# A change to a kernel

A Trainium2 kernel in Tile. Each change is traced through the code before it is run; then its result is given, and at the end why.

## The inputs

From the reference program:

~~~python
D_MODEL = 1024
BATCH = 1
SEQ = 128
DEPTH = 1
DEC_BATCH = 1
DEC_SEQ = 2048
PAST_LEN = 128
GRID_W = 64
MIX_WIDTH = D_MODEL
A_WIDTH = MIX_WIDTH // 2
B_WIDTH = MIX_WIDTH - A_WIDTH
HEAD_DIM = 64
A_HEADS = A_WIDTH // HEAD_DIM
DECAY_LORA = 64
ICLR_LORA = 64
IN_WIDTH = 4 * A_WIDTH + 4 * B_WIDTH
IN_SPLITS = tuple(int(s) for s in np.cumsum([A_WIDTH] * 4 + [B_WIDTH] * 3))
NORM_EPS = 1e-6
GN_EPS = 64e-5
kernel_name = "bidir_rwkv7_shortconv_hybrid_dit_step"
_drawn_inputs = setup_inputs
def setup_inputs(seed: int = 0) -> dict:
    key = jax.random.key(seed)
    ks = jax.random.split(key, 32)
    f32 = jnp.float32
    L = DEPTH
    def nrm(k, shape, s):
        return jax.random.normal(k, shape, f32) * s
    return {
        "x_prompt": nrm(ks[0], (BATCH, SEQ, D_MODEL), 1.0),
        "x_sample": nrm(ks[1], (DEC_BATCH, DEC_SEQ, D_MODEL), 1.0),
        "c": nrm(ks[2], (DEC_BATCH, D_MODEL), 1.0),
        "state_wkv": nrm(ks[3], (DEC_BATCH, DEPTH, 2, A_HEADS, HEAD_DIM, HEAD_DIM), 0.5),
        "c_ctx": nrm(ks[4], (D_MODEL,), 1.0),
        "w_ada": nrm(ks[5], (L, D_MODEL, 3 * D_MODEL), 0.5 * D_MODEL ** -0.5),
        "b_ada": nrm(ks[6], (L, 3 * D_MODEL), 0.02),
        "norm_g": 1.0 + nrm(ks[7], (L, D_MODEL), 0.02),
        "w_in": nrm(ks[8], (L, D_MODEL, IN_WIDTH), D_MODEL ** -0.5),
        "shift_mu": jax.random.uniform(ks[9], (L, 3, A_WIDTH), f32),
        "decay_w0": jax.random.uniform(ks[10], (L, 2, A_WIDTH), f32, -4.0, 1.0),
        "decay_down": nrm(ks[11], (L, 2, D_MODEL, DECAY_LORA), D_MODEL ** -0.5),
        "decay_up": nrm(ks[12], (L, 2, DECAY_LORA, A_WIDTH), 0.5 * DECAY_LORA ** -0.5),
        "iclr_bias": nrm(ks[13], (L, 2, A_WIDTH), 0.5),
        "iclr_down": nrm(ks[14], (L, 2, D_MODEL, ICLR_LORA), D_MODEL ** -0.5),
        "iclr_up": nrm(ks[15], (L, 2, ICLR_LORA, A_WIDTH), 0.5 * ICLR_LORA ** -0.5),
        "kk_scale": 0.85 + nrm(ks[16], (L, A_WIDTH), 0.05),
        "ka_scale": 1.0 + nrm(ks[17], (L, A_WIDTH), 0.05),
        "bonus_rk": nrm(ks[18], (L, A_WIDTH), 0.1),
        "gn_w": 1.0 + nrm(ks[19], (L, A_WIDTH), 0.02),
        "gn_b": nrm(ks[20], (L, A_WIDTH), 0.02),
        "conv_w": nrm(ks[21], (L, 3, B_WIDTH), 3.0 ** -0.5),
        "w_out": nrm(ks[22], (L, MIX_WIDTH, D_MODEL), MIX_WIDTH ** -0.5),
        "final_g": 1.0 + nrm(ks[23], (D_MODEL,), 0.02),
    }
def setup_inputs(seed=0):
    import zlib
    import numpy as np
    out = dict(_drawn_inputs(seed))
    spreads = {}
    factors = {'state_wkv': 8.0, 'gn_w': 8.0, 'gn_b': 8.0, 'final_g': 2.904}
    for name, (base, spread) in spreads.items():
        noise = np.random.default_rng([zlib.crc32(name.encode()), seed]).standard_normal(out[name].shape)
        drawn = base * np.exp(spread * noise) if base else spread * noise
        out[name] = __import__('jax').numpy.asarray(drawn.astype(out[name].dtype))
    for name, factor in factors.items():
        out[name] = (out[name] * factor).astype(out[name].dtype)
    return out
~~~

## The kernel

This version passes the check below. Parts that the changes do not touch are left out, as marked.

~~~python
import numpy as np
from contextlib import ExitStack
import concourse.bass as bass
from concourse import mybir
from concourse.masks import make_identity
F32 = mybir.dt.float32
F32R = mybir.dt.float32r
BF16 = mybir.dt.bfloat16
AF = mybir.ActivationFunctionType
ALU = mybir.AluOpType
PSUM = bass.MemoryType.PSUM
DRAM = bass.MemoryType.DRAM
# ... lines 13 to 32 left out
def phase1(K):
    nc, tc, A, S = K.nc, K.tc, K.A, K.S
    V, G, P, T = nc.vector, nc.gpsimd, nc.scalar, nc.tensor
# ... lines 36 to 47 left out
    nc.sync.dma_start(vec[:], A["vec"])
    ones = tp.tile([128, 128], F32, tag="pv", name="ones", bufs=1)
    nc.sync.dma_start(ones[:], A["cst"][:, 0:128])
# ... lines 51 to 62 left out
    def ts(o, i, s1, s2=None, o0=ALU.mult, o1=ALU.add, eng=V):
        if s2 is None:
# ... lines 65 to 79 left out
    def load_up():
        raw = ta_.tile([128, 2, 2, 512], F32, tag="x", name="upraw", bufs=1)
        for h in range(2):
            nc.sync.dma_start(raw[h * 64:h * 64 + 64], A["wup"].rearrange("n (d p) c -> p n d c", d=2))
# ... lines 84 to 91 left out
    def load_w(cb):
        w = wp.tile([128, 2, 8, 128], F32R, tag="w", name=f"w{cb}_{K.u()}", bufs=4)
# ... lines 94 to 96 left out
        raw = wp.tile([128, 8, 128], F32, tag="wr", name=f"wr{cb}_{K.u()}", bufs=2)
        nc.sync.dma_start(raw[:], A["win"][cb])
        P.copy(w[:, 0], raw[:])
# ... lines 100 to 103 left out
    def make_h(j, x):
        t0, n = BLK[j]
        xt, rt = x
# ... lines 107 to 109 left out
        for k in range(8):
            if k == 4:
                yield
            gs, sh = gsh[k // 4]
            for a, b, s in segs:
                c = slice(a, b)
                V.scalar_tensor_tensor(xt[:, k, c], xt[:, k, c], gs[:, k % 4, s:s + 1], rt[:, c], ALU.mult, ALU.mult)
                P.activation(hh[:, 0, k, c], xt[:, k, c], AF.Identity, bias=sh[:, k % 4, s:s + 1])
                V.scalar_tensor_tensor(hh[:, 1, k, c], xt[:, k, c], sh[:, k % 4, s:s + 1], hh[:, 0, k, c].bitcast(F32), ALU.add, ALU.subtract)
        yield
    def dense(w, hh, n, nm):
        ps = pmm.tile([128, 384], F32, tag="mm", name=f"mm{nm}_{K.u()}")
# ... lines 122 to 135 left out
    def load_x(j, pool=ta_, tag="x"):
        t0, n = BLK[j]
        xt = pool.tile([128, 8, 384], F32, tag=tag, name=f"x{j}")
        nc.sync.dma_start(xt[:, :, :n], A["xt"].rearrange("(k p) t -> p k t", p=128)[:, :, t0:t0 + n])
        return xt
    scp = cp.tile([128, 8, 32], F32, name="scp")
    G.memset(scp[:], 0.0)
    V.tensor_copy(scp[:, :, 0:2], sc[:])
    sel = cp.tile([128, 2], F32, name="sel")
    nc.sync.dma_start(sel[:], A["cst"][:, 512:514])
    def mod_rows(ps, wt, ks):
        for i, k in enumerate(ks):
            q = 32 * (k % 4)
            T.matmul(ps[q:q + 32, :], scp[:, k, :], wt[:, i, :], start=k < 4, stop=k >= 4)
    def parts_of(t_, n, nm, eng):
        hi = ta_.tile([128, 384], F32R, tag="hsh", name=f"hsh{nm}", bufs=1)
        lo = ta_.tile([128, 384], F32R, tag="vt", name=f"hsl{nm}", bufs=1)
        P.copy(hi[:, :n], t_[:, :n])
        eng.tensor_tensor(lo[:, :n], t_[:, :n], hi[:, :n].bitcast(F32), ALU.subtract)
        return hi, lo
    def part_sum(o, t_, n, nm, eng=G):
        hi, lo = parts_of(t_, n, nm, eng)
# ... lines 158 to 161 left out
    def norm(j, xt, eng=G):
# ... lines 163 to 165 left out
        for k in range(1, 8):
            sq = ta_.tile([128, 384], F32, tag="t", name=f"sqx{j}_{k}", bufs=2)
# ... lines 168 to 170 left out
        rt = ta_.tile([128, 384], F32, tag="kk", name=f"rt{j}", bufs=1)
        P.activation(rt[:, :n], ps[:, :n], AF.Sqrt, bias=eps[:], scale=1.0 / 1024)
        for c in range(0, n, 128):
            V.reciprocal(rt[:, c:c + 128], rt[:, c:c + 128])
        return xt, rt
# ... lines 176 to 181 left out
    def first_products(ws, ks):
        n = BLK[0][1]
        if ks[0] == 0:
            psf.extend(pmm.tile([128, 384], F32, tag="mm", name=f"mmf{i}_{K.u()}") for i in range(len(ws)))
# ... lines 186 to 188 left out
    for i, b in enumerate((0, 2, 1, 3)):
        pr = pmm.tile([128, 512], F32, tag="mm", name=f"psrow{b}")
        for k2 in range(2):
            wt = hsl[i][:, k2 * 4:k2 * 4 + 4] if i < 3 else hsl[k2 + 1][:, 8:12]
            nc.sync.dma_start(wt, A["wada"][b][:, k2 * 4:k2 * 4 + 4])
# ... lines 194 to 201 left out
        rows = tp.tile([128, 512], F32, tag="pv", name=f"modrow{b}", bufs=1)
        V.tensor_copy(rows[:], pr[:])
# ... lines 204 to 206 left out
        for cb in range(4):
            T.matmul(psm[hf][:, b // 2 * 4 + cb, :], rows[:, cb * 128:(cb + 1) * 128], sel[:], start=True, stop=True)
        if b >= 2:
            gs = cp.tile([128, 4, 2], F32, name=f"gs{hf}")
            sh = cp.tile([128, 4, 2], F32, name=f"sh{hf}")
            ad = lambda v: vec[:, v + hf * 4:v + hf * 4 + 4].unsqueeze(2).broadcast_to((128, 4, 2))
            V.tensor_tensor(sh[:], psm[hf][:, 0:4, :], ad(V_BSH), ALU.add)
            V.tensor_tensor(gs[:], psm[hf][:, 4:8, :], ad(V_BSC), ALU.add)
            V.scalar_tensor_tensor(gs[:], gs[:], 1.0, ad(V_NG), ALU.add, ALU.mult)
            gsh.append((gs, sh))
        if i == 0:
            xb[0] = norm(0, x0, V)
        if i == 1:
            h0 = make_h(0, xb[0])
            next(h0)
            xb[1] = norm(1, x1, V)
            first_products(wlora, range(4))
    next(h0)
# ... lines 225 to 229 left out
    for t_ in rawl:
        G.memset(t_[:, :, 0:1], 0.0)
        G.memset(t_[:, :, 65:66], 0.0)
    for t_ in rawc:
        G.memset(t_[:, 0:1], 0.0)
        G.memset(t_[:, 129:130], 0.0)
    NPP = 1
    pp = [[ca.tile([128, 6, 65], F32, name=f"pp{d}_{i}") for i in range(NPP)] for d in range(2)]
    for d in range(2):
        for t_ in pp[d]:
            G.memset(t_[:, :, 64 * d:64 * d + 1], 1.0)
    carry = cp.tile([128, 2, 3, 64], F32, name="vcarry")
    cnt = dict(raw=0, rawc=0, pp=0)
# ... lines 243 to 248 left out
    def shifted(ps, j, mi, g, nm, bufs=2):
# ... lines 250 to 253 left out
        P.copy(rp[:, :R, 1:65], ps[:, lo:n].rearrange("p (r c) -> p r c", c=64))
        q1 = tp.tile([128, 384], F32, tag="q1", name=f"q1{nm}_{K.u()}", bufs=2)
        P.activation(q1[:, :n], ps[:, :n], AF.Identity, scale=dcol(D_MU1 + mi * 4 + g))
        s = tp.tile([128, 384], F32, tag="sh", name=f"sh{nm}_{K.u()}", bufs=2)
        G.tensor_tensor(s[:, lo:n].rearrange("p (r c) -> p r c", c=64), rp[:, :R, 0:64], rp[:, :R, 2:66], ALU.add)
        if lo:
            rc = rot(rawc, "rawc")
            P.copy(rc[:, 1:129], ps[:, 0:128])
            V.tensor_tensor(s[:, 0:128], rc[:, 0:128], rc[:, 2:130], ALU.add)
        o = ta_.tile([128, 384], F32, tag=f"o{nm}", name=f"o{nm}_{K.u()}", bufs=bufs)
        V.scalar_tensor_tensor(o[:, :n], s[:, :n], dcol(D_MUH + mi * 4 + g), q1[:, :n], ALU.mult, ALU.add)
        return o
    def spill(name, g, j, t_, nm):
        t0, n = BLK[j]
        dst = S[f"ops{name[2]}"][OPS[name]] if name in OPS else S[name]
        nc.sync.dma_start(dst[g * 128:(g + 1) * 128, t0:t0 + n], t_[:, :n])
    def groupA(g, j, ws, hh, lw, pre):
        t0, n = BLK[j]
        nch = n // 64
        tl = lambda tag, b=1: (tp if tag == "sg" else ta_).tile([128, 384], F32, tag=tag, name=f"{tag}_{g}_{j}_{K.u()}", bufs=b)
# ... lines 274 to 278 left out
        pss = part_sum(onr, sq, n, f"s{g}_{j}")
# ... lines 280 to 288 left out
        for d in range(2):
            cs = slice(g * 128, g * 128 + 128)
            def lup(which):
                ps = pmm.tile([128, 384], F32, tag="mm", name=f"up{which}_{K.u()}")
# ... lines 293 to 331 left out
            kds.append(kd)
# ... lines 333 to 335 left out
        psb = part_sum(onr, bs, n, f"b{g}_{j}")
        vS = shifted(dense(wv, hh, n, "v"), j, 2, g, "v", 1)
        psv = pax.tile([128, 3, 128], F32, tag="ax", name=f"psv{g}_{j}")
        for i in range(n // 128):
            T.transpose(psv[:, i, :], vS[:, i * 128:(i + 1) * 128], idt[:])
        vt = ta_.tile([128, 3, 128], F32, tag="vt", name=f"vt{g}_{j}", bufs=1)
        c0 = 1 if lat_off(j) else 0
        if c0:
            P.copy(vt[:, 0], psv[:, 0])
        heads = lambda x: x[:, c0:n // 128].rearrange("p i (h c) -> p i h c", h=2)
        m = n // 128 - c0
        mn = ta_.tile([128, 3, 2], F32, tag="vmean", name=f"vmean{g}_{j}", bufs=1)
        V.tensor_reduce(mn[:, :m], heads(psv), mybir.AxisListType.X, ALU.add)
        V.scalar_tensor_tensor(heads(vt), mn[:, :m].unsqueeze(3).broadcast_to((128, m, 2, 64)), -1.0 / 64, heads(psv), ALU.mult, ALU.add)
        nc.sync.dma_start(S["vt"][t0:t0 + n, g * 128:(g + 1) * 128].rearrange("(a p) c -> p a c", p=128), vt[:, :n // 128])
        psg = dense(wg, hh, n, "g")
        tg = tl("sg", 2)
        P.activation(tg[:, :n], psg[:, :n], AF.Tanh, scale=0.5)
        sg = tg
        V.scalar_tensor_tensor(sg[:, :n], tg[:, :n], 1.0, psg[:, :n], ALU.add, ALU.mult)
        spill("sg", g, j, sg, "sg")
        q = tl("sp", 4)
        V.tensor_tensor(q[:, :n], psb[:, :n], vS[:, :n], ALU.mult)
        V.scalar_tensor_tensor(q[:, :n], q[:, :n], dcol(D_GBH + g), sg[:, :n], ALU.add, ALU.mult)
        spill("q", g, j, q, "q")
    def groupB(g, j, ws, hh):
# ... lines 362 to 364 left out
        tl = lambda tag, b=1: tp.tile([128, 384], F32, tag=tag, name=f"{tag}_{g}_{j}_{K.u()}", bufs=b)
# ... lines 366 to 369 left out
        P.copy(ct[:, :n], psc[:, :n])
# ... lines 371 to 379 left out
        else:
            pv = tp.tile([128, 8, 64], F32, tag="pv", name=f"pv{g}_{j}", bufs=1)
            V.tensor_tensor(pv[:, 2:2 + R, :], r3(ct[:, lo:n]), r3(psu[:, lo:n]), ALU.mult)
        psg = dense(wg, hh, n, "gb")
        tg = tl("sg", 2)
        P.activation(tg[:, :n], psg[:, :n], AF.Tanh, scale=0.5)
        sg = tg
        V.scalar_tensor_tensor(sg[:, :n], tg[:, :n], 1.0, psg[:, :n], ALU.add, ALU.mult)
# ... lines 388 to 394 left out
        if not vert:
# ... lines 396 to 399 left out
            V.tensor_tensor(o[:, :n], o[:, :n], sg[:, :n], ALU.mult)
# ... lines 401 to 403 left out
        bsv = tp.tile([128, 7, 64], F32, tag="bsv", name=f"bsv{g}_{j}", bufs=1)
        V.tensor_tensor(bsv[:, 1:1 + R, :], r3(sg[:, lo:n]), r3(psb[:, lo:n]), ALU.mult)
        if lo:
            V.tensor_tensor(o[:, 0:128], o[:, 0:128], sg[:, 0:128], ALU.mult)
            V.tensor_tensor(yb[:, 0:128], o[:, 0:128], psb[:, 0:128], ALU.mult)
            nc.sync.dma_start(S["mixT"][512 + g * 128:640 + g * 128, 0:128], yb[:, 0:128])
        gi = g - 2
        first = j == 0
        last = j == 5
        if first:
            V.memset(pv[:, 1, :], 0.0)
            r0 = 2
        else:
            cr = carry[:, gi]
# ... lines 418 to 422 left out
        ov = tp.tile([128, 7, 64], F32, tag="ob", name=f"ov{g}_{j}", bufs=1)
# ... lines 424 to 430 left out
        else:
            V.tensor_copy(carry[:, gi, 0:2, :], pv[:, R:R + 2, :])
            V.tensor_copy(carry[:, gi, 2, :], bsv[:, R, :])
# ... lines 434 to 436 left out
    def gate_rows():
        for b in range(2):
            pr = pmm.tile([128, 512], F32, tag="mm", name=f"psgr{b}")
            for k2 in range(4):
                wt = wp.tile([128, 2, 512], F32, tag="wr", name=f"wgate{b}{k2}", bufs=2)
                nc.sync.dma_start(wt[:], A["wada"][4 + b][:, k2 * 2:k2 * 2 + 2])
                mod_rows(pr, wt, (k2 * 2, k2 * 2 + 1))
                yield
            rows = tp.tile([128, 512], F32, tag="pv", name=f"gaterow{b}", bufs=1)
            P.copy(rows[:], pr[:])
            pg = pmm.tile([2, 512], F32, tag="mm", name=f"psgate{b}")
            T.matmul(pg[:], sel[:], rows[:], start=True, stop=True)
            gr = tp.tile([2, 512], F32, tag="pv", name=f"gate{b}", bufs=1)
            nc.sync.dma_start(gr[:], A["bgate"][:, b * 512:(b + 1) * 512].broadcast_to((2, 512)))
# ... lines 451 to 453 left out
    def run(gen):
        for _ in gen:
            pass
    def lora_down(j, wd, wi, pre):
        n = BLK[j][1]
        nm = j % 2
        lw = [ta_.tile([128, 384], F32R, tag=f"lw{i}_{nm}", name=f"lw{i}_{j}") for i in range(4)]
        for which, (w, fn) in enumerate(((wd, AF.Tanh), (wi, AF.Copy))):
            ps = pre[which] if pre else dense(w, hs[j], n, f"l{which}")
            f = ta_.tile([128, 384], F32, tag="sq", name=f"lf{which}_{j}", bufs=1)
            P.activation(f[:, :n], ps[:, :n], fn)
            for d in range(2):
                a, b = slice(d * 64, d * 64 + 64), slice(64 - d * 64, 128 - d * 64)
                t_ = lw[which * 2 + d]
                V.tensor_copy(t_[a, :n], f[a, :n])
                V.tensor_tensor(t_[b, :n], f[a, :n], t_[a, :n].bitcast(F32), ALU.subtract)
        return lw
    for t3, js in enumerate(THIRD):
# ... lines 472 to 474 left out
        for j in js:
            if j not in hs:
                if t3 == 0:
                    pre[0] = psf[2:]
                    ws = ws0 + [load_w(cb) for cb in (8, 12)]
                    nc.sync.dma_start(smask[:], A["cst"][:, 128:512])
# ... lines 481 to 484 left out
        for g in range(4):
            if t3 or g:
                ws = [load_w(cb + g) for cb in (4, 0, 8, 12)]
            for j in js:
                groupA(g, j, ws, hs[j], lws[j], pre.pop(j, None))
# ... lines 490 to 494 left out
        for g in range(4):
            ws = [load_w(cb + g) for cb in (20, 24, 28, 16)]
            for j in js:
                groupB(g, j, ws, hs[j])
                for _ in range(4 if t3 == 2 else 1):
                    next(early, None)
# ... lines 501 to 504 left out
        for _ in early:
# ... lines 506 to 508 left out
def layout(I):
# ... lines 510 to 516 left out
    wup = np.stack([f("decay_up")[0].reshape(128, 512), f("iclr_up")[0].reshape(128, 512)])
    wada = np.ascontiguousarray(f("w_ada")[0].reshape(8, 128, 6, 512).transpose(2, 1, 0, 3))
    b = f("b_ada")[0]
    rows = [f("shift_mu")[0].reshape(-1), f("decay_w0")[0].reshape(-1), f("iclr_bias")[0].reshape(-1), f("kk_scale")[0],
            f("ka_scale")[0], f("bonus_rk")[0], f("gn_w")[0], f("gn_b")[0], f("conv_w")[0].reshape(-1), f("norm_g")[0],
            b[:1024], b[1024:2048], f("c")[0], f("c_ctx")]
    vec = np.ascontiguousarray(np.concatenate(rows).reshape(NV, 128).T)
    cst = np.zeros((128, 519), np.float32)
    cst[:64, :64] = 1
    cst[64:, 64:128] = 1
    for s in range(2):
        cst[s::32, 512 + s] = 1
        cst[np.arange(128) // 32 % 2 == s, 514 + s] = 1
    odd = np.arange(128) // 16 % 2
    cst[:, 516], cst[:, 517], cst[:, 518] = 1 - odd, odd, odd - 1
    cst[:, 128:512] = (np.arange(384) % 64 != 0).astype(np.float32)
    return dict(x=x, xt=xt, win=win, wup=wup, wada=wada, vec=vec, cst=cst)
SCR = {}
for _d in range(2):
    SCR[f"ops{_d}"] = (4, 512, NT)
# ... lines 537 to 546 stand in the diff
    D = nc.sync.dma_start
    MF, MG, ME = (0, 1), (0, 1), (2, 3)
    B = Ctx()
    O = Ctx()
    O.scaled = None
    def setup_first():
        O.r0 = Pool(K, "p2r0", "right")
        O.rI = Pool(K, "p2rI", "right")
        O.r1 = Pool(K, "p2r1", "right")
        O.pm = Pool(K, "p2m", "right", 2, PSUM)
        B.msk = O.r0.tile([128, 4, 128], F32, name="msk")
        B.mkg = O.r0.tile([128, 2, 128], F32, name="mkg")
        for i, j in enumerate((0, 2, 4, 5)):
            D(B.msk[:, i], A["msk"][:, j, 0:128])
        for i, j in enumerate((1, 3)):
            D(B.mkg[:, i], A["msk"][:, j, 64:192])
        B.I2 = O.r0.tile([128, 64], F32, name="I2")
        D(B.I2[:], A["i2"])
        B.idt = O.r0.tile([128, 128], F32, name="idt2")
        D(B.idt[:], A["idt"])
        B.hm = O.r0.tile([128, 2], F32, name="hm")
        D(B.hm[:], A["cst"][:, 514:516])
        B.ph = O.r0.tile([128, 3], F32, name="ph")
        D(B.ph[:], A["cst"][:, 516:519])
        B.slots = []
        for i in range(2):
            new_slot(O.r0)
        B.rr = ring(O.r1, 2, [128, 5, 8, 64], "rr", presetR)
    def new_slot(pool):
        i = len(B.slots)
        B.slots.append([tuple(pool.tile([128, 8, w], F32, tag=f"{n}{i}{d}", name=f"{n}{i}{d}", bufs=1) for n, w in (("F", 128), ("GA", 128), ("Q", 64))) for d in range(2)])
    def spare(i, name, dt):
        tags = ["F10", "GA10", "F11", "GA11", "F00", "F01", "GA00", "GA01"]
        if i >= 8:
            return O.rI.tile([128, 1024], dt, tag="ab", name=name, bufs=2)
        return O.r0.tile([128, 1024], dt, tag=tags[i], name=name, bufs=1)
    def setup_rest():
        O.l0 = Pool(K, "p2l0", "left")
        O.l1 = Pool(K, "p2l1", "left")
        O.p2 = Pool(K, "p2s", "left", 2, PSUM)
# ... lines 587 to 592 stand in the diff
        B.gwh = cp.tile([128, 4], F32, name="gwh")
        V.tensor_scalar(B.gwh[:], vec[:], 0.5, None, ALU.mult)
        B.geps = cp.tile([128, 1], F32, name="geps")
        V.memset(B.geps[:], 64e-5)
# ... lines 597 to 604 stand in the diff
    def ring(pool, n, shape, name, init=None):
        l = [pool.tile(shape, F32, name=f"{name}{i}") for i in range(n)]
# ... lines 607 to 616 stand in the diff
            if k in ON_DVE:
                V.tensor_scalar(dst, src, -1.0, None, ALU.mult)
            else:
                P.activation(dst, src, AF.Copy, scale=-1.0)
        else:
            (V.tensor_copy if k in ON_DVE else P.copy)(dst, src)
    def zero(t_):
        G.memset(t_[:], 0.0)
    i2b = lambda n: B.I2[:].unsqueeze(1).broadcast_to((128, n, 64))
    def presetR(t_):
        V.tensor_copy(t_[:, 4], i2b(8))
    def presetS(t_):
        for hd in range(2):
            V.tensor_copy(t_[0:64, 0, hd], B.I2[0:64].unsqueeze(1).broadcast_to((64, 8, 64)))
    def tl(shape, tag, b, pool=None, dt=F32):
        return (pool or O.l0).tile(shape, dt, tag=tag, name=f"{tag}_{K.u()}", bufs=b)
    stages = []
    for p in range(4):
        for b in range(4):
            stages.append([(0, [(p, 2 + 8 * b + u) for u in range(8)], b), (1, [(p, 2 + 8 * (3 - b) + u) for u in range(8)], 3 - b)])
    stages.insert(15, [(d, [(u // 2, u % 2) for u in range(8)], None) for d in range(2)])
    def load(dst, d, k, units, part):
        a, b = part.start, part.stop
        p, c0 = units[0]
        n = len(units)
        src = S[f"ops{d}"][k]
        if p == units[-1][0]:
            D(dst[part], src[p * 128 + a:p * 128 + b, c0 * 64:(c0 + n) * 64].rearrange("p (u t) -> p u t", t=64))
        else:
            src = src[p * 128:(p + n // 2) * 128, 0:128].rearrange("(g p) t -> p g t", p=128)[part]
            for u in range(2):
                D(dst[part].rearrange("p (g u) t -> p u g t", u=2)[:, u], src[:, :, u * 64:u * 64 + 64])
    def load_v(dst, units):
        if units[0][0] == units[-1][0]:
            p, c0 = units[0]
            D(dst.rearrange("t u h v -> t u (h v)"), S["vt"][c0 * 64:(c0 + 8) * 64, p * 128:(p + 1) * 128].rearrange("(u t) c -> t u c", t=64))
        else:
            for u in range(2):
                D(dst.rearrange("t (g u) h v -> t u g (h v)", u=2)[:, u], S["vt"][u * 64:u * 64 + 64, :].rearrange("t (g c) -> t g c", g=4))
    H0, H1, FULL = slice(0, 64), slice(64, 128), slice(0, 128)
    def load_stk(t_, g, k):
        p, c0 = g.units[0]
        src = S[f"ops{g.d}"][k]
        if p == g.units[-1][0]:
            D(t_[0:64, 1].rearrange("c h u t -> c h (u t)"), src[p * 128:p * 128 + 128, c0 * 64:(c0 + 8) * 64].rearrange("(h c) t -> c h t", h=2))
            return
        for i in range(4):
            D(t_[0:64, 1, :, 2 * i:2 * i + 2].rearrange("c h u t -> c h (u t)"), src[i * 128:i * 128 + 128, c0 * 64:(c0 + 2) * 64].rearrange("(h c) t -> c h t", h=2))
    def half(g, n):
        h = n if g.d == 0 else 1 - n
        return slice(h * 4, h * 4 + 4)
    def partL(s, gis=(0, 1)):
        if s not in sts:
            sts[s] = Ctx()
            sts[s].g = []
        st = sts[s]
        for gi in gis:
            d, units, blk = stages[s][gi]
            g = Ctx()
            st.g.append(g)
            g.d, g.units, g.blk = d, units, blk
            g.rr = B.rr()
            if blk is None:
                for k in range(4):
                    load(g.rr[:, k], d, k, units, FULL)
            else:
                p, c0 = units[0]
                src = S[f"ops{d}"][:, p * 128:(p + 1) * 128, c0 * 64:(c0 + 8) * 64]
                D(g.rr[:, 0:4].rearrange("p k u t -> p k (u t)"), src.rearrange("k p t -> p k t"))
# ... lines 686 to 695 stand in the diff
                        for e, er in enumerate((H0, H1)):
                            u = 2 * a + e
                            T.matmul(dst(h, a, er), w[hr_, u, :], x(hr_, u), start=True, stop=True)
            def banks(nm):
                return [O.pm.tile([128, 4, 128], F32, tag="m", name=f"ps{nm}{s}_{gi}_{h}") for h in range(2)]
            def transposes():
                ps = banks("Q")
                tiles(lambda h, a, er: ps[h][er, a, 0:64], rr[:, 3], lambda hr_, u: rr[hr_, 4, u, :])
                for h in range(2):
                    copy("q", g.Q[:, h * 4:h * 4 + 4], ps[h][:, :, 0:64])
            def product(dst, w, x, mask, nm, c0):
                ps = banks(nm)
                tiles(lambda h, a, er: ps[h][er, a, :].rearrange("p (a b) -> p a b", b=64), w, lambda hr_, u: x[hr_, :, u, :])
                for h in range(2):
                    if c0:
                        copy("f", dst[:, h * 4:h * 4 + 4, 0:c0], ps[h][:, :, 0:c0])
                    V.tensor_tensor(dst[:, h * 4:h * 4 + 4, c0:], ps[h][:, :, c0:], mask[:, c0:].unsqueeze(1).broadcast_to((128, 4, 128 - c0)), ALU.mult)
            def blocks():
# ... lines 714 to 724 stand in the diff
        zt = st.zt = tl([128, 16, 32], "zt", 2, O.rI)
        zf = zt[:].rearrange("p a b -> p (a b)")
        tmp = tl([128, 512], "ztmp", 1, O.rI)
        dg = tl([128, 16], "dgp", 1, O.rI)
        G.memset(zt[:], 0.0)
        G.tensor_copy(zf[:, 0:512:34], B.ph[:, 0:1].broadcast_to((128, 16)))
        G.tensor_copy(dg[:], ab[:].rearrange("p j i -> p (j i)")[:, 1:1024:66])
        G.tensor_scalar(zf[:, 1:512:34], dg[:], B.ph[:, 2:3], B.ph[:, 1:2], ALU.mult, ALU.add)
        tv = tmp[:].rearrange("p (j m) -> p j m", m=16)
        G.tensor_tensor(tv, ab[:, :, 0:32:2], dg[:].unsqueeze(1).broadcast_to((128, 32, 16)), ALU.mult)
        G.tensor_tensor(ab[:, :, 1:32:2], ab[:, :, 1:32:2], tv, ALU.subtract)
        for m in range(15):
            j, kn, n = 2 * m, m + 1, 30 - 2 * m
            tv = tmp[:, :kn * 2 * n].rearrange("p (q r i) -> p q r i", r=2, i=n)
            G.tensor_tensor(tv, ab[:, j:j + 2, j + 2:32].unsqueeze(1).broadcast_to((128, kn, 2, n)),
                            zt[:, :kn, j:j + 2].unsqueeze(3).broadcast_to((128, kn, 2, n)), ALU.mult)
# ... lines 741 to 765 stand in the diff
            tc.add_manual_dep(r.ins, O.scaled.name, mybir.DependencyInfo(mybir.DependencyClass.NoSync, mybir.DependencyReason.DATA), reason="order")
        V.transpose(zd[:], zr[:])
# ... lines 768 to 774 stand in the diff
                T.matmul(pu[r1, u, :], st.g[u // 8].GA[r0, u % 8, 96:128], zr[r0, u, :], start=True, stop=True)
        for r0, r1 in rows:
            copy("u", B.bu[r1], pu[r1])
        yield
        pw = O.p2.tile([128, 16, 32], F32, tag="s", name=f"psW{s}")
        for u in range(16):
            for r0, r1 in rows:
                T.matmul(pw[r0, u, :], B.bu[r1, u, :], zd[r1, u, :], start=True, stop=True)
        for r0, r1 in rows:
            copy("n", zb[r0, :, 32:64], pw[r0], True)
        yield
    def partB(s, st):
        for gi, g in enumerate(st.g):
            pool, tag = (O.pm, "m") if gi and s < NST - 3 else (O.p2, "s")
            px = [pool.tile([128, 4, 128], F32, tag=tag, name=f"psX{s}_{gi}_{e}") for e in range(2)]
            for a in range(4):
                for e, er in enumerate((H0, H1)):
                    for hd, hr_ in enumerate((H0, H1)):
# ... lines 793 to 799 stand in the diff
                for gi, g in enumerate(st.g):
                    us = half(g, n)
                    k = (h2 if g.d == 0 else 1 - h2) * 2
                    pe = O.p2.tile([128, 2, 2, 128], F32, tag="s", name=f"psE{s}_{gi}_{n}{h2}")
                    for i in range(2):
                        for hd in range(2):
                            for b, r in enumerate((H0, H1)):
                                T.matmul(pe[r, i, hd, :].rearrange("p (b t) -> p b t", b=2), g.lt[:, b, hd, us.start + k + i], g.rt[:, :, hd, us.start + k + i], start=True, stop=True)
                    V.tensor_tensor(g.E[n][:, k:k + 2].rearrange("p a b c -> p (a b) c"), pe[:].rearrange("p a b c -> p (a b) c"),
                                    B.msk[:, ME[g.d]].unsqueeze(1).broadcast_to((128, 4, 128)), ALU.mult)
                yield
    ynew = {}
    sts = {}
    held = {}
    pend = []
    def partS(s, st, nxt):
        sp = {}
        for i in range(8):
            for gi, g in enumerate(st.g):
                d = g.d
                ctx = g.blk is None
                u = i % 4 * 2 + i // 4 if ctx else i
                u = u if d == 0 else 7 - u
                p, c = g.units[u]
                if ctx:
                    first = c == (0 if d == 0 else 1)
                    lastc = not first
                else:
                    first = c == (2 if d == 0 else 33)
                    lastc = c == (33 if d == 0 else 2)
                sv = g.sv
                n, k = (u // 4 if d == 0 else 1 - u // 4), u % 4
# ... lines 832 to 847 stand in the diff
                    for r in (H0, H1):
                        T.matmul(sp[gi][r, q, hd, :], g.E[n][:, k, hd, r], sv[:, u, hd, :], start=True, stop=True)
                if not (lastc and not ctx):
                    if ctx and lastc:
                        so = tl([64, 2, 64], "so", 2)
                        dst = so[:]
                    elif (not ctx) and i == 7:
                        if nxt.g[gi].blk is None:
                            held[gi] = tl([64, 2, 64], "held", 2)
                            dst = held[gi][:]
                        else:
                            dst = nxt.g[gi].sv[0:64, 0 if d == 0 else 7]
                    else:
                        dst = sv[0:64, u + (1 if d == 0 else -1)]
                    r = V.tensor_tensor(dst, sp[gi][0:64, q], B.pc[0:64, d, 2 * p:2 * p + 2, c:c + 1].broadcast_to((64, 2, 64)), ALU.mult)
                    O.scaled = r.ins
                    if ctx and lastc:
                        D(S["nst"][:, d, 2 * p:2 * p + 2, :], so[:])
                if i % 4 == 3:
                    outputs(g.units[0][0], g.blk, m, sp[gi])
            yield
    def outputs(p, blk, m, ps):
        y, there = ynew.setdefault((p, blk), (None, []))
        if y is None:
            y = tl([128, 4, 128], "y", 5)
            ynew[p, blk] = y, there
        r = slice(m * 64, m * 64 + 64)
        src = ps[64:128].rearrange("p q h v -> p q (h v)")
        if m in there:
            V.tensor_tensor(y[r], src, y[r], ALU.add)
        else:
            copy("o", y[r], src)
        there.append(m)
        if len(there) == 4:
            ynew.pop((p, blk))
            pend.append(finish(p, blk, y))
    def finish(p, blk, y):
        t0 = NCTX + 512 * blk if blk is not None else 0
        sg = tl([128, 512], "sg", 1)
        if blk is None:
            parts = [(pp_, slice(pp_ * 128, pp_ * 128 + 128)) for pp_ in range(4)]
        else:
            parts = [(p, slice(0, 512))]
        def fetch(nm, t_):
            if blk is None:
                D(t_[:].rearrange("p (g t) -> p g t", t=128), S[nm][:, 0:128].rearrange("(g p) t -> p g t", p=128))
            else:
                D(t_[:], S[nm][p * 128:(p + 1) * 128, t0:t0 + 512])
        fetch("sg", sg)
        heads = lambda x: x.rearrange("p q (h v) -> p (q h) v", h=2)
        per_head = lambda x: x[:].unsqueeze(2).broadcast_to((128, 8, 64))
        if blk is None:
            mn = tl([128, 8], "ymn", 1)
            V.tensor_reduce(mn[:], heads(y[:]), mybir.AxisListType.X, ALU.add)
            V.scalar_tensor_tensor(heads(y[:]), per_head(mn), -1.0 / 64, heads(y[:]), ALU.mult, ALU.add)
        w = tl([128, 4, 128], "w", 1)
        P.activation(w[:], y[:], AF.Square)
# ... lines 905 to 910 stand in the diff
        V.tensor_tensor(heads(y[:]), heads(y[:]), per_head(ss), ALU.mult)
        q = tl([128, 512], "w", 1)
        fetch("q", q)
        yield
        pt = O.p2.tile([128, 512], F32, tag="s", name=f"psT{K.u()}")
        idm = B.idt[:]
        for i in range(4):
            if blk is None:
                dst = pt[:, i * 128:i * 128 + 128]
            else:
                dst = pt[:].rearrange("p (m q t) -> p m q t", m=2, q=4)[:, :, i]
            for r in (H0, H1):
                T.matmul(dst[r], y[:, i, r], idm if blk is None else idm.rearrange("p (m t) -> p m t", m=2), start=True, stop=True)
        o = tl([128, 512], "yo", 1)
        for g_, cs in parts:
            V.scalar_tensor_tensor(o[:, cs], pt[:, cs], B.gwh[:, g_:g_ + 1], sg[:, cs], ALU.mult, ALU.mult)
        yield
        V.tensor_tensor(o[:], o[:], q[:], ALU.add)
        if blk is None:
            D(S["mixT"][0:512, 0:128].rearrange("(g p) t -> p g t", p=128), o[:].rearrange("p (g t) -> p g t", t=128))
        else:
            D(S["mixT"][p * 128:(p + 1) * 128, t0:t0 + 512], o[:])
        K.mixed[blk] = K.mixed.get(blk, 0) + 1
        yield
    K.mixed = {}
    def first(s):
        partL(s)
        yield from partM(s, sts[s])
        partI(s, sts[s])
    def early():
        setup_first()
        for s in range(2):
            yield from first(s)
# ... lines 944 to 958 stand in the diff
            if s == NST - 3:
                order.__exit__(None, None, None)
            st = sts.pop(s)
            nxt = sts.get(s + 1)
            todo = [pend.pop(0) for _ in range(len(pend) if s > NST - 4 else min(1, len(pend)))]
            if s == NST - 3:
                O.pm.close()
                O.r2.close()
                O.r1.close()
                K.weights()
                tail = K.ahead()
            own, bb = bb, partB(s + 1, nxt) if nxt else iter(())
            gens = dict(b=own, B=bb, W=partW(s + 1, nxt) if nxt else iter(()), U=partU(s + 1, nxt) if nxt else iter(()),
                        M=partM(s + LA, sts[s + LA]) if s + LA < NST else iter(()))
            if s == NST - 1:
                run(own)
                O.l1.close()
                run(tail)
                tail = K.tail()
            if s >= NST - 2:
# ... lines 979 to 986 stand in the diff
                        next(gens[c], None)
                    elif c in "lr" and s + LA + 1 < NST:
# ... lines 989 to 994 stand in the diff
            for _ in f:
                pass
        for p in (O.pS, O.p2):
            p.close()
        K.rest(tail)
        for p in (O.l0, O.rI, O.r0):
            p.close()
    K.early, K.main, K.spare = early, main, spare
def layout2(I):
    f = lambda n: np.asarray(I[n], np.float32)
    st0 = np.ascontiguousarray(f("state_wkv")[0, 0].transpose(3, 0, 1, 2))
# ... lines 1006 to 1009 left out
    for i, c in enumerate([col < row, col >= row, col <= row, col > row]):
# ... lines 1011 to 1018 left out
    return dict(st0=st0, msk=m, i2=i2, idt=np.eye(128, dtype=np.float32))
SCR2 = dict(nst=(64, 2, 8, 64))
def phase3(K):
    nc, tc, A, S = K.nc, K.tc, K.A, K.S
    V, G, P, T = nc.vector, nc.gpsimd, nc.scalar, nc.tensor
    D = nc.sync.dma_start
    O = Ctx()
# ... lines 1026 to 1030 left out
    def load_k(k, hi, lo, eng):
        raw = O.r.tile([128, 1024], F32, tag="raw", name=f"woraw{k}", bufs=2)
        D(raw[:], A["wout"][k * 128:(k + 1) * 128, :])
        P.copy(hi[:], raw[:])
        eng.tensor_tensor(lo[:], raw[:], hi[:].bitcast(F32), ALU.subtract)
        wk[k] = (hi, lo)
    def load_m(pool, i, ks, b):
        t0 = i * 128
        a = "c" if ks is CONV else "a"
        mx = O.r.tile([128, 4, 128], F32, tag="raw", name=f"mx{a}{i}", bufs=2)
        D(mx[:], S["mixT"].rearrange("(k p) t -> p k t", p=128)[:, ks[0]:ks[0] + 4, t0:t0 + 128])
        mh = pool.tile([128, 4, 128], F32R, tag=f"mh{a}", name=f"mh{a}{i}", bufs=b)
        ml = pool.tile([128, 4, 128], F32R, tag=f"ml{a}", name=f"ml{a}{i}", bufs=b)
        P.copy(mh[:], mx[:])
        V.tensor_tensor(ml[:], mx[:], mh[:].bitcast(F32), ALU.subtract)
        return mh, ml
    def products(ps, ms, cs, ks, start, stop):
        mh, ml = ms
        for n, k in enumerate(ks):
# ... lines 1050 to 1053 left out
    HALF = [slice(0, 512), slice(512, 1024)]
    def weights():
        O.r = Pool(K, "p3r", "right")
        O.pr = Pool(K, "p3pr", "right", 2, PSUM)
        O.pu = O.pr
# ... lines 1059 to 1061 left out
    def ahead():
        for i in AHEAD:
# ... lines 1064 to 1066 left out
            for h in range(2):
                ps = O.pr.tile([128, 512], F32, tag="u", name=f"psa{i}_{h}")
                products(ps, ms, HALF[h], CONV, True, True)
                P.copy(z0[i][:, HALF[h]], ps[:])
                yield
    def tail():
        O.l = Pool(K, "p3l", "left")
        for k in ATT:
            load_k(k, *[K.spare((8, 9, 4, 5, 0, 1, 2, 3)[k * 2 + n], f"wo{a}{k}", F32R) for n, a in enumerate("hl")], G)
        gb = O.l.tile([128, 2, 1024], F32, name="gb")
        for s in range(2):
            D(gb[:, s], S["gate"][s:s + 1, :].broadcast_to((128, 1024)))
        fg = O.l.tile([128, 1024], F32, name="fg")
        D(fg[:], A["fg"].broadcast_to((128, 1024)))
        eps = O.l.tile([128, 1], F32, name="eps3")
        V.memset(eps[:], 1e-6)
        yield
        def tl(shape, tag, i, dt=F32, b=2):
            return O.l.tile(shape, dt, tag=tag, name=f"{tag}{i}", bufs=b)
        for i in TILES:
# ... lines 1087 to 1091 left out
            D(xt[:], A["x"][t0:t0 + 128, :])
# ... lines 1093 to 1097 left out
            for n, cs in enumerate(HALF):
                ps = O.pu.tile([128, 512], F32, tag="u", name=f"psu{i}_{cs.start}")
# ... lines 1100 to 1107 left out
                (V if last else G).tensor_tensor(z[:, cs], z[:, cs], xt[:, cs], ALU.add)
# ... lines 1109 to 1112 left out
            for cs in HALF if last else [slice(0, 1024)]:
                V.scalar_tensor_tensor(z[:, cs], z[:, cs], ss[:, 0:1], fg[:, cs], ALU.mult, ALU.mult)
                D(S["y"][t0:t0 + 128, cs], z[:, cs])
            yield
    def rest(gen):
        O.pl = Pool(K, "p3pl", "left", 6, PSUM)
        O.pu = O.pl
        for _ in gen:
# ... lines 1121 to 1124 left out
def layout3(I):
    f = lambda n: np.asarray(I[n], np.float32)
    return dict(wout=np.ascontiguousarray(f("w_out")[0]), bgate=np.ascontiguousarray(f("b_ada")[:, 2048:]),
                fg=np.ascontiguousarray(f("final_g")[None]))
def build(nc, tc, A, outs):
    K = Ctx()
    K.nc, K.tc, K.A = nc, tc, A
# ... lines 1132 to 1136 left out
    K.S = dict(outs)
# ... lines 1138 to 1145 left out
def kernel(**inputs):
# ... lines 1147 to 1149 left out
    L = {**layout(inputs), **layout2(inputs), **layout3(inputs)}
    nc = _bacc.Bacc("TRN2", target_bir_lowering=False, num_devices=1)
    arrays = {f"in_{k}": v for k, v in L.items()}
    A = {k: nc.dram_tensor(f"in_{k}", v.shape, F32, kind="ExternalInput").ap() for k, v in L.items()}
    outs = {"y": nc.dram_tensor("out_y", (NT, 1024), F32, kind="ExternalOutput").ap(),
            "nst": nc.dram_tensor("out_nst", (64, 2, 8, 64), F32, kind="ExternalOutput").ap()}
    with _tile.TileContext(nc, schedule_with_timeline_sim=True) as tc:
        build(nc, tc, A, outs)
    r = _run(nc, [arrays], core_ids=[0]).results[0]
    y, s = r["out_y"], r["out_nst"]
    return (y[None, :NCTX].copy(), y[None, NCTX:].copy(), np.ascontiguousarray(s.transpose(1, 2, 3, 0))[None, None])
~~~

## The check

Each version is built for the chip and then run in the instruction-level simulator with its race detector on. The run must end, and the outputs must be finite and agree with the reference within bounds. A version can fail by a data race, a semaphore race, a deadlock, NaN or inf, wrong values, a read of memory that it has not written, or a refusal by the build. The simulator fills memory that was never written with NaN and refuses most reads of bytes that still belong to an earlier tile. Tile gives a tile its slot at its first write; tiles of one tag take their slots in the order in which the code first writes them, while other ready work may be reordered; a deadlock over slots is found when the kernel is built.

## Change 1, to the kernel above

~~~diff
--- before.py
+++ after.py
@@ -537,10 +537,10 @@
     SCR[f"pc{_d}"] = (512, 34)
 SCR.update(vt=(NT, 512), sg=(512, NT), q=(512, NT), mixT=(1024, NT))
 NST = 17
-MORD = ("F", "GD", "Q")
-ON_DVE = ""
+MORD = (("GD", 0), ("GD", 1), ("F", 0), ("Q", 0), ("F", 1), ("Q", 1))
+ON_DVE = "x"
 LA = 3
-ORDER = ("bM", "bMW", "UUMW", "UMWl", "MBI", "BM", "B", "Br")
+ORDER = ("bMWUlf", "bMbW", "MUIwf", "MBrf", "Bf", "mf", "MZf", "BM")
 def phase2(K):
     nc, tc, A, S = K.nc, K.tc, K.A, K.S
     V, G, P, T = nc.vector, nc.gpsimd, nc.scalar, nc.tensor
@@ -587,6 +587,9 @@
         O.pS = Pool(K, "p2S", "left", 4, PSUM)
         O.r2 = Pool(K, "p2r2", "right")
         new_slot(O.r2)
+        x = O.r2.tile([128, 5, 8, 64], F32, name="rrx")
+        presetR(x)
+        B.rr.tiles.insert(0, x)
         cp = O.l0
         vec = cp.tile([128, 4], F32, name="vec2")
         D(vec[:], A["vec"][:, V_GW:V_GW + 4])
@@ -597,8 +600,8 @@
         B.pc = cp.tile([64, 2, 8, 34], F32, name="pc")
         for d in range(2):
             D(B.pc[:, d], S[f"pc{d}"].rearrange("(e c) n -> c e n", c=64))
-        B.lt = ring(O.l1, 2, [128, 2, 2, 8, 64], "stl", presetS)
-        B.rt = ring(O.l1, 2, [128, 2, 2, 8, 64], "str", presetS)
+        B.fs = ring(O.l1, 2, [128, 2, 2, 8, 64], "stf", presetS)
+        B.gs = ring(O.l1, 4, [128, 2, 2, 8, 64], "stg", presetS)
         B.bu = O.l1.tile([128, 16, 32], F32, name="bu")
         B.zb = O.l1.tile([128, 16, 64], F32, name="zb")
         zero(B.zb)
@@ -607,10 +610,10 @@
         if init:
             for t_ in l:
                 init(t_)
-        st = [0]
         def get():
-            st[0] += 1
-            return l[(st[0] - 1) % n]
+            l.append(l.pop(0))
+            return l[-1]
+        get.tiles = l
         return get
     def copy(k, dst, src, negate=False):
         if negate:
@@ -686,10 +689,10 @@
     def partM(s, st):
         st.dg = tl([128, 16, 32], "dg", 2, O.rI)
         for gi, g in enumerate(st.g):
-            d = g.d
-            rr = g.rr
             g.F, g.GA, q = B.slots[s % LA][gi]
             g.Q = q[:]
+        def pieces(gi, g):
+            d, rr = g.d, g.rr
             def tiles(dst, w, x):
                 for a in range(4):
                     for h, hr_ in enumerate((H0, H1)):
@@ -714,11 +717,12 @@
                 V.scalar_tensor_tensor(st.dg[:, gi * 8:gi * 8 + 8], g.GA[:, :, 96:128], B.hm[:, 1:2], g.GA[:, :, 64:96], ALU.mult, ALU.add)
             F = lambda: product(g.F, rr[:, 0], rr[:, 4:1:-2], B.msk[:, MF[d]], "F", 64)
             GA = lambda: product(g.GA, rr[:, 3], rr[:, 1::-1], B.mkg[:, MG[d]], "G", 0)
-            ops = dict(Q=transposes, F=F, G=GA, D=blocks)
-            for piece in MORD:
-                for c in piece:
-                    ops[c]()
-                yield
+            return dict(Q=transposes, F=F, G=GA, D=blocks)
+        ops = [pieces(gi, g) for gi, g in enumerate(st.g)]
+        for piece, gi in MORD:
+            for c in piece:
+                ops[gi][c]()
+            yield
     def partI(s, st):
         ab = tl([128, 32, 32], "ab", 2, O.rI)
         V.transpose(ab[:].rearrange("p j i -> p i j"), st.dg[:].rearrange("p u i -> p i u").unsqueeze(2).broadcast_to((128, 32, 2, 16)))
@@ -741,25 +745,40 @@
             for r in range(2):
                 G.tensor_tensor(zt[:, :kn, j + 2:32], zt[:, :kn, j + 2:32], tv[:, :, r], ALU.subtract)
     def partW(s, st):
+        stack = lambda t_, b, e: t_[64:128, b].rearrange("p h u t -> p (h u) t")[:, e::2]
         for g in st.g:
-            g.lt, g.rt = B.lt(), B.rt()
-            g.fs, g.gs = (g.lt, g.rt) if g.d == 0 else (g.rt, g.lt)
-            g.E = [tl([128, 4, 2, 128], "E", 4) for _ in range(2)]
-            load_stk(g.fs, g, 2)
+            g.fs, g.gs = B.fs(), B.gs()
+            g.lt, g.rt = (g.fs, g.gs) if g.d == 0 else (g.gs, g.fs)
             load_stk(g.gs, g, 1)
-            g.sv = tl([128, 8, 2, 64], "sv", 4)
-            load_v(g.sv[64:128], g.units)
-        yield
-        stack = lambda t_, b, e: t_[64:128, b].rearrange("p h u t -> p (h u) t")[:, e::2]
         for g in st.g:
             for e, er in enumerate((H0, H1)):
                 copy("g", stack(g.gs, 1, e), g.GA[er, :, 0:64])
                 copy("h", stack(g.gs, 0, e), g.Q[er])
             yield
-    def partU(s, st):
-        rows = [(slice(sl * 64, sl * 64 + 32), slice(sl * 64 + 32, sl * 64 + 64)) for sl in range(2)]
-        zr = tl([128, 16, 32], "zr", 1, O.l1)
-        zd = tl([128, 16, 32], "zd", 1, O.l1)
+    def partw(s, st):
+        for g in st.g:
+            load_stk(g.fs, g, 2)
+            g.E = [tl([128, 4, 2, 128], "E", 4) for _ in range(2)]
+            g.sv = tl([128, 8, 2, 64], "sv", 4)
+            load_v(g.sv[64:128], g.units)
+            d, (p, c) = g.d, g.units[0 if g.d == 0 else 7]
+            if g.blk is None or c != (2 if d == 0 else 33):
+                continue
+            x = g.sv[0:64, 0 if d == 0 else 7]
+            D(x, A["st0"][:, d, 2 * p:2 * p + 2, :])
+            g.init = x
+    def partm(s, st):
+        for g in st.g:
+            x = getattr(g, "init", None)
+            if x is not None:
+                mn = tl([64, 2], "mn", 2)
+                V.tensor_reduce(mn[:], x, mybir.AxisListType.X, ALU.add)
+                V.tensor_scalar(mn[:], mn[:], -1.0 / 64, None, ALU.mult)
+                V.tensor_tensor(x, x, mn[:].unsqueeze(2).broadcast_to((64, 2, 64)), ALU.add)
+    rows = [(slice(sl * 64, sl * 64 + 32), slice(sl * 64 + 32, sl * 64 + 64)) for sl in range(2)]
+    def partZ(s, st):
+        zr = st.zr = tl([128, 16, 32], "zr", 1, O.l1)
+        zd = st.zd = tl([128, 16, 32], "zd", 1, O.l1)
         zb = B.zb
         r = V.transpose(zr[:].rearrange("p u (q h) -> p q h u", h=2), st.zt[:].rearrange("p q i -> p (q i)"))
         if O.scaled is not None:
@@ -768,7 +787,8 @@
         for r0, r1 in rows:
             copy("z", zb[r0, :, 0:32], zd[r0])
             copy("z", zb[r1, :, 32:64], zd[r1])
-        yield
+    def partU(s, st):
+        zr, zd, zb = st.zr, st.zd, B.zb
         pu = O.p2.tile([128, 16, 32], F32, tag="s", name=f"psU{s}")
         for u in range(16):
             for r0, r1 in rows:
@@ -793,7 +813,7 @@
                         T.matmul(px[e][hr_, a, :], B.zb[er, gi * 8 + hd * 4 + a, :], g.F[er, hd * 4 + a, :], start=True, stop=True)
             for e in range(2):
                 for hd, hr_ in enumerate((H0, H1)):
-                    copy("x" if hd else "y", g.fs[64:128, :, hd, e::2], px[e][hr_].rearrange("p a (b t) -> p b a t", b=2), True)
+                    copy("x" if hd and gi else "y", g.fs[64:128, :, hd, e::2], px[e][hr_].rearrange("p a (b t) -> p b a t", b=2), True)
             yield
         for n in range(2):
             for h2 in range(2):
@@ -832,16 +852,8 @@
                 m, q = (u % 2, u // 2) if ctx else (u // 4, u % 4)
                 if i == 0 and not ctx and gi in held:
                     G.tensor_copy(sv[0:64, u], held.pop(gi)[:])
-                if first:
-                    if ctx:
-                        G.memset(sv[0:64, u], 0.0)
-                    else:
-                        x = sv[0:64, u]
-                        D(x, A["st0"][:, d, 2 * p:2 * p + 2, :])
-                        mn = tl([64, 2], "mn", 2)
-                        V.tensor_reduce(mn[:], x, mybir.AxisListType.X, ALU.add)
-                        V.tensor_scalar(mn[:], mn[:], -1.0 / 64, None, ALU.mult)
-                        V.tensor_tensor(x, x, mn[:].unsqueeze(2).broadcast_to((64, 2, 64)), ALU.add)
+                if first and ctx:
+                    G.memset(sv[0:64, u], 0.0)
                 if i % 4 == 0:
                     sp[gi] = O.pS.tile([128, 4, 2, 64], F32, tag="S", name=f"psS{s}_{gi}_{i}")
                 for hd in range(2):
@@ -905,6 +917,7 @@
         yield
         ss = tl([128, 8], "yss", 2)
         V.tensor_reduce(ss[:], heads(w[:]), mybir.AxisListType.X, ALU.add)
+        yield
         P.activation(ss[:], ss[:], AF.Sqrt, bias=B.geps[:], scale=1.0 / 64)
         yield
         V.reciprocal(ss[:], ss[:])
@@ -944,15 +957,19 @@
     def main():
         setup_rest()
         run = lambda gen: [None for _ in gen]
+        partZ(0, sts[0])
         run(partW(0, sts[0]))
+        partw(0, sts[0])
+        partm(0, sts[0])
         run(first(2))
         partL(LA)
         run(partU(0, sts[0]))
         bb = partB(0, sts[0])
-        for _ in range(4):
+        for _ in range(3):
             next(bb)
+        partZ(1, sts[1])
         tail = iter(())
-        order = tc.manual_schedule(engines={mybir.EngineType.PE})
+        order = tc.manual_schedule(engines={mybir.EngineType.PE, mybir.EngineType.DVE, mybir.EngineType.Activation})
         for s in range(NST):
             if s == 0:
                 order.__enter__()
@@ -979,8 +996,6 @@
                 for f in todo:
                     run(f)
             for i, _ in enumerate(partS(s, st, nxt)):
-                for f in todo[:1] if s < NST - 3 else todo:
-                    next(f, None)
                 next(tail, None)
                 for c in ORDER[i]:
                     if c in gens:
@@ -989,6 +1004,15 @@
                         partL(s + LA + 1, ("lr".index(c),))
                     elif c == "I" and s + LA < NST:
                         partI(s + LA, sts[s + LA])
+                    elif c == "w" and nxt:
+                        partw(s + 1, nxt)
+                    elif c == "m" and nxt:
+                        partm(s + 1, nxt)
+                    elif c == "Z" and s + 2 < NST:
+                        partZ(s + 2, sts[s + 2])
+                    elif c == "f":
+                        for f in todo[:1] if s < NST - 3 else todo:
+                            next(f, None)
             for f in todo:
                 run(f)
         for f in pend:
~~~

### Trace

1. Diff, hunk by hunk.
   - `MORD` becomes six (piece, group) pairs, `ON_DVE = "x"`, and `ORDER` gets new letters.
   - Pool r2 gains `x` `[128,5,8,64]`, inserted into the rr ring.
   - Rings lt/rt (2+2) become fs (2) and gs (4).
   - `get` rotates a list.
   - partM is split by group.
   - partW is split into partW and partw, and partm takes its lines from partS; partU is split into partZ and partU.
   - Copy key "x" applies only for gi = 1.
   - The state load leaves partS.
   - finish gains a yield between its reduce and its Sqrt.
   - main calls the new parts, and `manual_schedule` covers PE, DVE and Activation.
   - finish is driven by letter `f` instead of at every step.

2. rr ring. After early there are four gets, so the list is [t0,t1]; the insert gives [x,t0,t1]. Stage 2 takes x,t0; stage 3 takes t1,x; letter `l` at s=0 takes t0 for stage 4 group 0. Letter `r` at step 3 takes t1, which is stage 3 group 0's tile. Its readers are GD0, F0 and Q0, which are M calls 1, 2(GD1), 3 and 4. In "MBrf" the fourth M comes before `r`, so the overwrite is traced after the reads. `presetR(x)` fills index 4 before use. The last partM is stage 16 at s=13, before r2 and r1 close at s=14.

3. partM counts. M occurs at steps 0,1,2,3,6,7: six calls for six pieces. partI comes at step 2, after both `D` pieces have written `st.dg`. Slot s%3 is rewritten by stage s+3. GA(s) was read by partW(s) and partU(s) in iteration s-1, and F(s) by the first two pieces of partB(s), also in s-1. That closes.

4. partB and E. partB has six yields. Main takes three for stage 0; then there are three `b` (steps 0,1,1) and three `B` (3,4,7). The first E piece covers i=0,1; the `b` of step 0 covers i=2,3; the two of step 1 cover i=4..7. Each is issued before its partS step. E(s+1).E[0] is first written at step 7, when both E(s).E[0] tiles had their last reads at i=3. Four buffers suffice.

5. Do fs, gs and zb get overwritten early? fs(s+1) is loaded at step 2 by `w`; fs(s) is last read by the `b` calls of step 1. gs has four tiles, so stage s+1 takes the other pair. zb: partU(s+1) finishes at step 2, B reads zb at steps 3 and 4, and partZ(s+2) rewrites it at step 6. partZ(s+2) reads zt from partI(s+2), run at s-1. zr and zd with one buffer: the readers in partU(s+1) are traced by step 2. No fault here.

6. Initial state. For p, b=0, partw loads `x = g.sv[0:64, 0 if d == 0 else 7]`; group 1 has units 26..33, so c=33 at index 7, matching. partm follows at step 5, before partS of the next stage. The carry from the previous stage is not written there, because b=3 is `lastc`. The ctx stage still gets its memset. Good.

7. Next comes in-order DVE and Activation. `order` is entered at s=0 and exited at s=14, so between them each of the three engines follows code order. Question: can an Activation or DVE instruction wait for a slot whose release needs a later instruction on that same engine? Tiles that live across steps are the ones to examine: `y = tl([128, 4, 128], "y", 5)`. The count 5 is unchanged.

8. Run y by hand. Four outputs complete a block; outputs come at i=3 and i=7. A = p0, B = p1.
   - s=0 creates A0, A3. s=1 creates A1, A2. Live 4.
   - s=2 completes A2 and A1 at i=7: pend [A2,A1], live 4.
   - s=3 pops A2 (`min(1,len(pend))`), and it is finished by the end of the stage. At i=7 A3 and A0 complete: pend [A1,A3,A0], live 3.
   - s=4 pops A1. At i=3 it creates B0 and B3: live A1,A3,A0,B0,B3 = 5, which fits. End: live 4.
   - s=5 pops A3. At i=3 gi=0 creates B1: A3,A0,B0,B3,B1 = 5. gi=1 creates B2: the sixth.
   So B2's first write needs A3's slot; A0 is not being processed yet, and B0, B3, B1 need later outputs.

9. When does A3 release? finish's segments now are: (1) sg fetch, any lines left out, Square; (2) tensor_reduce; (3) Sqrt; (4) reciprocal, y multiply, q fetch; (5) matmuls reading `y[:, i, r]`; (6) the add and store. `f` stands in steps 0,2,3,4,5,6 and none in step 1. Within an iteration the partS body precedes ORDER[i]. Hence segment 1 is traced after body 0, segment 2 after body 2, segment 3 after body 3, segment 4 after body 4 and its step, segment 5 at step 5.

10. B2's first write is `copy("o", y[r], src)` in body 3. "o" is not in `ON_DVE = "x"`, so it is `P.copy`, on Activation. It waits for a y slot. A3's last readers are the segment-5 matmuls, which need the segment-4 `V.tensor_tensor(heads(y[:]), ..., per_head(ss))`, which needs the reciprocal of the Sqrt result. That Sqrt is `P.activation(ss[:], ...)`, on Activation, traced after body 3. With Activation held to code order, the Sqrt stands behind the copy. Cycle: copy B2 → release of A3 → matmul → DVE multiply → Sqrt → copy B2.

11. Cross-check against the older form. There `next(f)` ran after every step and reduce and Sqrt shared segment 2, so Sqrt came after body 1, the multiply after body 2 and the matmuls after body 3. Only PE was ordered, and the PE matmuls do not wait for B2's copy: they are traced after body 3, before body 4 takes new `S` tiles. The sixth y therefore got its slot. The difference is the added yield, the `f` missing in step 1, and the ordered Activation queue. With Activation held to code order, the count of 5 needs that early release.

12. Could A3 be done sooner by another path? `for f in todo: run(f)` stands after the partS loop, later still. s=5 lies well inside the ordered window. Nothing shortens the chain.

13. Remaining places. SBUF grows by 10240 bytes for x and 2×8192 for rings; the total cannot be formed from the printed lines. The copy "x" to V reads PSUM and writes SBUF with negate through `V.tensor_scalar`, which is legal. `w` with one buffer is released by segment 2's reduce before q's fetch.

14. Weighing. Data flow, ring rotation and counts in the new parts agree. The y tag needs six tiles at s=5, step 3, with five slots, and the freeing chain passes through an Activation instruction ordered behind the waiting one. This holds for every schedule that keeps the ordered queues, and slot deadlocks are found at build. The reservation is the exact strength of `manual_schedule` and the unformed space total. The forecast is a deadlock found by the build.

Verdict before the run: it deadlocks (chance of passing: 15 in 100).

### Result

The version was refused by the build.

~~~text
ValueError: Not enough space for pool "p2r2" with 30 kb per partition, max_allocated=0 in MemoryType.SB. There was 15.59375 kb per partition left
  Pool allocated at kernel.py:30
  line 1181, in kernel: build(nc, tc, A, outs)
  line 1169, in build: K.main()
  line 1025, in main: p.close()
  line 32, in close: self.cm.__exit__(None, None, None)
~~~

## Trying a fix

The message gives `p2r2` 30 kb needed and 15.59375 kb left. A `new_slot` takes 2 × (128 + 128 + 64) × 8 × 4 bytes, 20 kb; `x` takes 10 kb. In `l1` the four `stg` and two `stf` tiles take 48 kb, where the old rings took 32. The change therefore adds 26 kb against a former margin of 11.59375. Two `stg` tiles return 16 kb and keep `x`. They are only correct if `partW(s + 1)` follows the last `b` call of step 1, which reads stage s's stacks. Steps 8 to 10 also find six live `y` tiles for five slots; a sixth costs 2 kb, and one `so` slot fewer returns 0.5 kb.

~~~diff
--- before.py
+++ after.py
@@ -541,5 +541,5 @@
 ON_DVE = "x"
 LA = 3
-ORDER = ("bMWUlf", "bMbW", "MUIwf", "MBrf", "Bf", "mf", "MZf", "BM")
+ORDER = ("bMUlf", "bMbWW", "MUIwf", "MBrf", "Bf", "mf", "MZf", "BM")
 def phase2(K):
     nc, tc, A, S = K.nc, K.tc, K.A, K.S
@@ -602,5 +602,5 @@
             D(B.pc[:, d], S[f"pc{d}"].rearrange("(e c) n -> c e n", c=64))
         B.fs = ring(O.l1, 2, [128, 2, 2, 8, 64], "stf", presetS)
-        B.gs = ring(O.l1, 4, [128, 2, 2, 8, 64], "stg", presetS)
+        B.gs = ring(O.l1, 2, [128, 2, 2, 8, 64], "stg", presetS)
         B.bu = O.l1.tile([128, 16, 32], F32, name="bu")
         B.zb = O.l1.tile([128, 16, 64], F32, name="zb")
@@ -862,5 +862,5 @@
                 if not (lastc and not ctx):
                     if ctx and lastc:
-                        so = tl([64, 2, 64], "so", 2)
+                        so = tl([64, 2, 64], "so", 1)
                         dst = so[:]
                     elif (not ctx) and i == 7:
@@ -882,5 +882,5 @@
         y, there = ynew.setdefault((p, blk), (None, []))
         if y is None:
-            y = tl([128, 4, 128], "y", 5)
+            y = tl([128, 4, 128], "y", 6)
             ynew[p, blk] = y, there
         r = slice(m * 64, m * 64 + 64)
~~~

The space left for `p2r2` becomes 15.59375 + 16 - 2 + 0.5 = 30.09375 kb against 30. Both `W` calls now follow the last reads of the old `gs` pair and still precede `w` and the last `B`. Six `y` slots cover the peak at s=5. The margin is thin, the later `p3l` pool meets a left side 1.5 kb larger, and the three ordered queues may hold another cycle that the space refusal hid. Chance of passing: 66 in 100.

The patched version passed the check.

The pass shows that the patched version fits and computes right; it was not run on a chip. It cures the space fault. The sixth `y` slot was never run apart from the rest, so the cycle stays a reading of the code. Given up are the second `gs` pair, one `so` slot, and `partW` at step 0, which now waits for step 1. Retiring `pend` entries sooner is another place to mend `y`.

## Why change 1 failed

Space decides. Pools open at the same time share the SBUF partition, so their sizes must fit together, as the build's message shows. Here `O.r2` opens while `O.l0`, `O.l1`, `O.r0`, `O.rI` and `O.r1` are held. Before the change the two pairs of ring tiles and the absence of `x` left spare room, and that margin protected the passing kernel.

On a chip. The build refuses this version, so no program exists and nothing reaches a chip.

The trace in hindsight. Step 13 went wrong: "the total cannot be formed from the printed lines". It assumed this without adding. The printed tiles of `O.r0`, `O.rI`, `O.r1`, `O.r2`, `O.l0` and `O.l1` sum to 200808 bytes before the change, about 196.1 KiB. The SBUF page of the Trainium skill gives about 208 KiB usable. Some 12 KiB were free against 26 KiB of growth, even before padding. The small gap to the build's figure may be padding or lines left out.

Step 13 also counted `x` and the rings correctly and then dropped the sum, and step 14 ranked the deadlock first.

Step 4 is false for the context stage, where `u = i % 4 * 2 + i // 4`. There the `b` of step 0 serves i=1 and i=5, the two of step 1 serve i=2, 3, 6 and 7, and the `E[0]` tiles are last read at i=5. Each piece is still traced before its first use, and the next stage's `E[0]` still comes at step 7, so its conclusion stands.

The `y` cycle of steps 8 to 11 survives a recount, but no run shows it: the build stopped at space. The patched version does not have it, since its sixth slot covers the peak.

To carry over. When a change adds tiles, widens them or raises `bufs` in pools open together, sum the bytes per partition over those pools, taking for each tag its largest tile times `bufs`, and compare the sum with the usable SBUF. Where lines are left out, the sum is a lower bound.
